# A change to a kernel

A Trainium2 kernel in raw Bass. Each change is traced through the code before it is run; then its result is given, and at the end why.

## The inputs

From the reference program:

~~~python
D_MODEL = 1024
BATCH = 1
SEQ = 256
DEPTH = 4
DEC_BATCH = 1
DEC_SEQ = 64
PAST_LEN = 128
CHUNK = 64
N_MIXERS = 3
N_A = (DEPTH + 2) // 3
N_B = (DEPTH + 1) // 3
N_C = DEPTH // 3
NORM_EPS = 1e-6
ROPE_THETA = 500000.0
Q_BLOCK = 128
A_HEADS = 16
A_HEAD_DIM = 64
A_KV_HEADS = 2
A_ROT = A_HEAD_DIM // 4
IDX_HEADS = 8
IDX_DIM = 64
IDX_ROT = IDX_DIM // 4
TOPK_MAX = 256
A_O_Q = A_HEADS * A_HEAD_DIM
A_O_K = A_O_Q + A_KV_HEADS * A_HEAD_DIM
A_O_V = A_O_K + A_KV_HEADS * A_HEAD_DIM
A_O_QI = A_O_V + IDX_HEADS * IDX_DIM
A_O_KI = A_O_QI + IDX_DIM
A_IN = A_O_KI + IDX_HEADS
B_HEAD_DIM = 64
B_HEADS = D_MODEL // B_HEAD_DIM
B_DECAY_LORA = 64
B_ICL_LORA = 64
B_GATE_LORA = 128
B_GN_EPS = 64e-5
C_HEADS = 16
C_NOPE = 64
C_ROPE = 32
C_V = 64
C_Q_RANK = 512
C_KV_RANK = 256
C_IN = C_Q_RANK + C_KV_RANK + C_ROPE
D_FF = 2816
CONV_W = 3
kernel_name = 'hybrid_dsa_rwkv7_mla_convffn_step'
F32 = jnp.float32
~~~

The reference program's inputs, by name, type and shape:

~~~text
x_prompt: float32 [1, 256, 1024]
x_sample: float32 [1, 64, 1024]
cache_a_k: float32 [2, 1, 128, 2, 64]
cache_a_v: float32 [2, 1, 128, 2, 64]
cache_a_idx: float32 [2, 1, 128, 64]
state_b_wkv: float32 [1, 1, 16, 64, 64]
state_b_shift: float32 [1, 1, 1024]
cache_c_latent: float32 [1, 1, 128, 256]
cache_c_rope: float32 [1, 1, 128, 32]
state_ffn_conv: float32 [4, 1, 2, 5632]
n_mix: float32 [4, 1024]
n_ffn: float32 [4, 1024]
n_final: float32 [1024]
a_w_in: float32 [2, 1024, 1864]
a_w_out: float32 [2, 1024, 1024]
b_mu: float32 [1, 6, 1024]
b_w_rkv: float32 [1, 3, 1024, 1024]
b_w0: float32 [1, 1024]
b_w1: float32 [1, 1024, 64]
b_w2: float32 [1, 64, 1024]
b_a0: float32 [1, 1024]
b_a1: float32 [1, 1024, 64]
b_a2: float32 [1, 64, 1024]
b_g1: float32 [1, 1024, 128]
b_g2: float32 [1, 128, 1024]
b_k_k: float32 [1, 1024]
b_k_a: float32 [1, 1024]
b_r_k: float32 [1, 16, 64]
b_ln_w: float32 [1, 1024]
b_ln_b: float32 [1, 1024]
b_w_out: float32 [1, 1024, 1024]
c_w_in: float32 [1, 1024, 800]
c_g_q: float32 [1, 512]
c_g_kv: float32 [1, 256]
c_w_uq: float32 [1, 512, 1536]
c_w_ukv: float32 [1, 256, 2048]
c_w_out: float32 [1, 1024, 1024]
f_w_up: float32 [4, 1024, 5632]
f_w_conv: float32 [4, 3, 5632]
f_b_conv: float32 [4, 5632]
f_w_down: float32 [4, 2816, 1024]
~~~

## The kernel

This version passes the check below. Parts that the changes do not touch are left out, as marked.

~~~python
from contextlib import ExitStack
import numpy as np
import concourse.bass as bass
from concourse import mybir
F32 = mybir.dt.float32
F32R = mybir.dt.float32r
ALU = mybir.AluOpType
ACT = mybir.ActivationFunctionType
D, KD = 1024, 8
SEQ, DEC, PAST = 256, 64, 128
T = DEC + SEQ
KEYS = PAST + T
# ... lines 13 to 16 left out
PAIRS = 8
# ... lines 18 to 115 left out
def build(nc, i_, o_):
# ... lines 117 to 170 left out
    with ExitStack() as ctx:
        base = [-(-nc.sbuf_base // 64) * 64]
        def at(name, shape, dt, offset):
            return nc.alloc_sbuf_tensor_at(name, shape, dt, offset=offset)
# ... lines 175 to 208 left out
        over = base[0]
# ... lines 210 to 237 left out
        sums = take("sums", [128, 3, 8])
# ... lines 239 to 274 left out
        CQ = take("CQ", [128, 6, T])
        LATF = take("LATF", [128, 2, KEYS])
        LATH, LATL = (take(nm, [128, 2, KEYS], F32R) for nm in ("LATH", "LATL"))
        take = region(over)
# ... lines 279 to 286 left out
        over_s = over + 7 * size([128, KD, T])
# ... lines 288 to 290 left out
        LTg = at("LTg", [128, T], F32, rms_at)
# ... lines 292 to 295 left out
        TK = at("TK", [128, 2, T], F32, rms_at)
        L1 = at("L1", [128, KD, 256], F32, over_s + size([128, KD, T]))
        L1X = at("L1X", [128, KD, 128], F32, over_s)
        L2 = at("L2", [128, 2, D], F32, over_s - size([128, KD, T]))
        XH2 = at("XH2", [128, KD, T], F32R, over_s - size([128, KD, T]))
        XL2 = at("XL2", [128, KD, T], F32R, over_s)
        def chunk_parts(name, address):
            return at(name, [128, PAIRS, CHUNK], F32, address)
# ... lines 304 to 318 stand in the diff
        lw_at = over + 7 * size([128, KD, T])
        state_s, state_p, YC, YS, YN = (chunk_parts(nm, lw_at + PART_B * z)
                                        for z, nm in enumerate(("state_s", "state_p", "YC", "YS", "YN")))
        YH = at("YH", [128, KD, T], F32R, over + 3 * size([128, KD, T]))
        YL = at("YL", [128, KD, T], F32R, over + 4 * size([128, KD, T]))
        take = region(over + 9 * size([128, KD, T]) + size([128, T]) + size([128, KD, 5]) + size([128, KD]) + size([128, 16]) + size([16, 128]))
        ysum, vsum, yroot, yinv = (take(nm, [128, KD]) for nm in ("ysum", "vsum", "yroot", "yinv"))
# ... lines 326 to 335 left out
        (tile_evac, perm_done, cos_done, rope_done, turned, turned_in, dots_done, relu_done, score_done,
         mask_done, mask_copied, picked, first_sample) = map(sem, ("tile_evac perm_done cos_done rope_done turned turned_in dots_done "
# ... lines 338 to 349 left out
        norm_of, k_ = {}, 1
# ... lines 351 to 380 left out
        (state_in, rec_begun, rec_pe, rec_act, rec_dve, kb_done, p0_done, iqt_done, y_sq, y_var, y_root, y_normed, y_parts) = map(
            sem, "state_in rec_begun rec_pe rec_act rec_dve kb_done p0_done iqt_done y_sq y_var y_root y_normed y_parts".split())
# ... lines 383 to 387 left out
        CHUNKS = 5
        PREP = ("J0", "J1", "J2", "J3", "T0", "T1", "vt0", "vt1")
        PE_ORDER = [(nm, 0) for nm in ("s0", "m") + PREP]
        for c in range(CHUNKS):
            d, e, last = c - 1, c + 1, c + 1 == CHUNKS
            PE_ORDER += [("m2", c), ("m2T", c)]
            PE_ORDER += [("p2", c)]
            PE_ORDER += [("yt", d - 1)] if d > 0 else []
            PE_ORDER += [("m4", c)]
            PE_ORDER += [("x1", d)] if c else []
            PE_ORDER += [("m4T", c), ("p4", c)]
            PE_ORDER += [("u1", d)] if c else []
            PE_ORDER += [("m8", c)]
            PE_ORDER += [("u2", d)] if c else [(nm, e) for nm in PREP[:4]]
            PE_ORDER += [("p8", c)]
            PE_ORDER += [("u3", d)] if c else [(nm, e) for nm in PREP[4:]]
            PE_ORDER += [("qT", c), ("q", c) if last else ("m", e)]
            PE_ORDER += [("z", d), ("y", d)] if c else []
            PE_ORDER += [(nm, e) for nm in PREP] if c and not last else []
            PE_ORDER += [("rhs", c)] if not last else []
            PE_ORDER += [("zt", d)] if c == 1 else []
        c = CHUNKS - 1
        PE_ORDER += [("q2", c), ("rhs", c), ("h", c), ("x1", c), ("yt", c - 1), ("u3", c), ("y", c), ("z", c), ("yt", c), ("zt", c)]
        ON_DVE = ("m", "J0", "J1", "J2", "J3", "p2", "p4", "p8", "h", "u1", "u2", "u3", "z", "y", "yt")
        TOKENS = ((slice(0, 64), slice(64, 128)), (slice(64, 128), slice(0, 64)))
        BEGUN = {(nm, d): 2 * z + y + 1 for z, d in enumerate(d for d in range(CHUNKS) if d != 1) for y, nm in enumerate(("rhs", "y"))}
        PE_AT = {key: z + 1 for z, key in enumerate(PE_ORDER)}
        DVE_AT = {key: z + 1 for z, key in enumerate(key for key in PE_ORDER if key[0] in ON_DVE)}
        ACT_AT = {key: z + 1 for z, key in enumerate(key for key in PE_ORDER if key[0] not in ON_DVE)}
        MIX_BANKS = [(PE_AT[nm, CHUNKS - 1] - 1) % 8 for nm in ("h", "x1")]
        def bank_of(name, c):
# ... lines 419 to 424 stand in the diff
            else:
                eng.wait_ge(rec_act, ACT_AT[name, c])
        def over_pairs(name):
            return C(name).rearrange("p (o n) -> p o n", o=1).to_broadcast([128, PAIRS, CHUNK])
        def over_rows(t):
            return t.rearrange("p (q o) -> p q o", o=1).to_broadcast([128, PAIRS, CHUNK])
# ... lines 431 to 438 left out
        def _(sp):
            g0 = slice(VOFF["n_mix"], VOFF["n_mix"] + 8)
            sp.dma_start(V[:, g0], i_["vec"][:, g0]).then_inc(first_in, 16)
            first = raw[0][:, 0:2048].rearrange("p (k w) -> p k w", w=256)
            for half, done in enumerate((first_raw, w_raw[0])):
                k_ = slice(4 * half, 4 * half + 4)
                sp.dma_start(first[:, k_, :], slabs[0].loads[0][1][:, k_, :]).then_inc(done, 16)
            def load(n, f=None, i=None):
                s = slabs[n]
                for dst, src in s.loads:
                    sp.dma_start(raw[n % 2][:, 0:s.kt * s.w].rearrange("p (k w) -> p k w", w=s.w)[:, :, dst:dst + src.shape[2]],
# ... lines 450 to 458 left out
            def low_rank_weights():
                sp.wait_ge(x_done, 8 * xs_of[norm_of[1, "mix"]] + 8)
                for dst, src in ((L2[0:64, 0, :], i_["b_w2"][0]), (L2[64:128, 0, :], i_["b_a2"][0]), (L2[:, 1, :], i_["b_g2"][0])):
                    sp.dma_start(dst, src).then_inc(lora_in, 16)
            n = 1
            while n < N:
                s = slabs[n]
                if s.kind == "up":
                    layer = s.layer
                    w = i_["f_w_up"][layer]
                    with sp.Fori(0, NF // 2) as i:
                        for j in range(2):
                            wait_free(i * 2 + (n + j))
                            dst = raw[(n + j) % 2][:, 0:2048].rearrange("p (k w) -> p k w", w=256)
                            for h in range(2):
                                src = w[:, bass.ds((i * 2 + j) * 128 + h * DFF, 128)].rearrange("(k p) n -> p k n", p=128)
                                sp.dma_start(dst[:, :, h * 128:h * 128 + 128], src).then_inc(w_raw[(n + j) % 2], 16)
# ... lines 476 to 478 left out
                else:
                    wait_free(n)
                    if s.kind == "out" and s.layer == 1 and s.idx == 0:
                        sp.wait_ge(rec_pe, PE_AT["q", CHUNKS - 1])
# ... lines 483 to 495 left out
        r_, e_, q_ = 0, 0, 0
# ... lines 497 to 508 left out
        def _(pool):
            chain = Chain(pool, pool_c)
            stores = [0]
            def store(dst, src):
                pool.dma_start(dst, src).then_inc(stored, 16)
# ... lines 514 to 516 left out
            def squares(j, n_tiles=8):
                for k in range(n_tiles):
# ... lines 519 to 524 left out
                    else:
                        pool.wait_ge(ssq_done, c - 1)
                        pool.tensor_tensor(ssq[:, :], ssq[:, :], sq[:, (c - 1) % 2, :], ALU.add).then_inc(ssq_done, 1)
            squares(0)
            def split_lo(n, first, end):
# ... lines 530 to 532 left out
                for part in range(first, end):
                    c_ = slice(w_ * part, w_ * part + w_)
                    ins = pool.tensor_tensor(lo[n % 2][:, c_], raw[n % 2][:, c_], hi[n % 2][:, c_].bitcast(F32), ALU.subtract)
# ... lines 536 to 545 left out
            def rope_sum(q, sin, dst, rows=128):
                c_, s_ = qcos[0:rows, q % 2, :], qsin[0:rows, q % 2, :]
# ... lines 548 to 550 left out
                pool.tensor_tensor(dst, c_, s_, ALU.add).then_inc(rope_done, 1)
            def ffn(layer):
# ... lines 553 to 563 left out
                def step(f, j, first):
# ... lines 565 to 569 left out
                    for c, n_ in ((0, 64), (64, SEQ)):
                        cols_ = slice(c + 2 + 2 * (c > 0), c + 2 + 2 * (c > 0) + n_)
                        ins = pool.tensor_tensor(upad[:, j, :, cols_], upad[:, j, :, cols_],
# ... lines 573 to 586 left out
            def pool_rwkv(layer):
                s0 = first_slab[layer, "mix"]
                pool.wait_ge(shift_out, 1)
                for z, name in enumerate(("b_shift_sample", "b_shift_prompt")):
# ... lines 591 to 605 left out
                def side_by_side(c):
                    if c:
                        pool.wait_ge(rec_pe, PE_AT["T1", c - 1])
                    cols_ = slice(64 * c, 64 * c + 64)
                    for e, (writes, keys_) in enumerate(TOKENS):
                        r_ = slice(64 * e, 64 * e + 64)
                        pool.tensor_copy(KB[r_, :, keys_], K[r_, :, cols_])
                        ins = pool.tensor_copy(KB[r_, :, writes], A[r_, :, cols_])
                    ins.then_inc(kb_done, 1)
                def inverse_begun(c):
# ... lines 616 to 624 stand in the diff
                        pool.dma_start(dst[e], src[64 * e:64 * e + 64, :, :]).then_inc(s_, 16)
                pool.wait_ge(mx_done, KD)
                pool.wait_ge(mm_done, done_after[s0 + 11])
                side_by_side(0)
                inverse_begun(0)
                side_by_side(1)
                for c in range(CHUNKS - 1):
                    inverse_begun(c + 1)
                    if c + 2 < CHUNKS:
                        side_by_side(c + 2)
                    if c == 1:
                        taken(pool, "zt", 0)
                        state_out("b_wkv_sample", state_s, state_stored)
                taken(pool, "qT", CHUNKS - 1)
                pool.tensor_tensor(IQT[:, :, :], N2[:, :, :], over_pairs("eye"), ALU.add).then_inc(iqt_done, 1)
                taken(pool, "zt", CHUNKS - 1)
                state_out("b_wkv_prompt", state_p, stored)
                stores[0] += 2
            def pool_mla(layer):
                E, Rb, Q = E0[layer], R0[layer], Q0[layer]
                pool.wait_ge(x_done, 8 * xs_of[norm_of[layer, "mix"]] + 8)
                pool.dma_start(LATF[:, :, 0:PAST], i_["cache_c_latent"].rearrange("(k p) n -> p k n", p=128)).then_inc(cache_in, 16)
                pool.dma_start(KC[64:96, :, 0:PAST], i_["cache_c_rope"]).then_inc(cache_in, 16)
                squares(norm_of[layer, "ckv"], 2)
# ... lines 649 to 666 left out
                def pair_sum(p, cosines=4, sines=4):
# ... lines 668 to 671 left out
                    for h in (2 * p, 2 * p + 1):
                        at_ = slice(32 * (h % 4), 32 * (h % 4) + 32)
                        pool.tensor_tensor(QT[64:96, p % 2, h % 2, :], QC[at_, p // 2, :], QS[at_, p // 2, :], ALU.add).then_inc(head_roped, 1)
# ... lines 675 to 688 left out
            for layer in range(DEPTH):
                mixer, inst = layer % 3, layer // 3
                if mixer == 0:
# ... lines 692 to 715 left out
                    c_, s_ = qcos[0:64, r4 % 2, :], qsin[0:64, r4 % 2, :]
# ... lines 717 to 720 left out
                    pool.tensor_tensor(KIT[0:64, new], c_, s_, ALU.add).then_inc(rope_done, 1)
# ... lines 722 to 772 left out
        def _(pe):
# ... lines 774 to 822 left out
            def values(q, vals):
# ... lines 824 to 837 left out
                for e in range(2):
                    vs = vals(e)[1]
                    last = pe.matmul(outs[e][:, 0:64], vs, PT[0:64, 896 + 64 * e:960 + 64 * e], start=False, stop=True,
                                     skip_group_check=True)
# ... lines 842 to 882 left out
            def ffn(layer):
# ... lines 884 to 921 left out
                def row_sums():
# ... lines 923 to 927 left out
                    for z, c in enumerate(spans):
                        ins = pe.matmul(psum[7][:, z:z + 1], sq[:, (norm_base[norm_final] + 7) % 2, c], ones[:, 0:1], start=False, stop=True,
                                        skip_group_check=True)
# ... lines 931 to 1077 left out
            def pe_rwkv(layer):
# ... lines 1079 to 1099 left out
                def lora_rows(m):
# ... lines 1101 to 1106 left out
                    for a in range(3):
                        r_ = (slice(0, 64), slice(64, 128), slice(0, 128))[a]
# ... lines 1109 to 1147 left out
                HALF = (slice(0, 64), slice(64, 128))
                def bank_free(name, c):
                    z = PE_AT[name, c] - 1
                    if z >= 8:
                        taken(pe, *PE_ORDER[z - 8])
                    return bank_of(name, c)
                def col(q):
                    return slice(64 * q, 64 * q + 64)
                def heads_of(name, c, lhs, rhs, opens=True, closes=True):
                    out = bank_free(name, c) if opens else bank_of(name, c)
                    for q in range(PAIRS):
                        for e, r_ in enumerate(HALF):
                            last = pe.matmul(out[r_, col(q)], lhs(e, r_, q), rhs(e, r_, q), start=opens and (closes or q == 0),
                                             stop=closes, skip_group_check=True)
# ... lines 1162 to 1167 stand in the diff
                        for r_ in HALF:
                            last = pe.matmul(out[r_, col(q)], src[r_, q, :], ident[r_, r_], start=True, stop=True, skip_group_check=True)
                    last.then_inc(rec_pe, 1)
                def of(t, c):
                    return t[:, :, 64 * c:64 * c + 64]
                def key_products(c):
                    heads("m", c, of(MX, c), of(A, c))
# ... lines 1175 to 1184 stand in the diff
                        out = [bank_free(f"J{2 * g + e}", c) for e in range(2)]
                        for q in range(4 * g, 4 * g + 4):
                            for e, r_ in enumerate(HALF):
                                last = pe.matmul(out[e][:, 128 * (q % 4):128 * (q % 4) + 128].rearrange("p (a n) -> p a n", a=2),
                                                 KB[r_, q, :], AR[r_, :, q, 64 * c:64 * c + 64],
                                                 start=True, stop=True, skip_group_check=True)
                                if q % 4 == 3:
                                    last.then_inc(rec_pe, 1)
                def turns(c):
                    out = [bank_free(f"T{e}", c) for e in range(2)]
                    for q in range(PAIRS):
                        for e, r_ in enumerate(HALF):
                            last = pe.transpose(out[e][:, col(q)], KB[r_, q, :], ident[r_, r_])
                            if q == PAIRS - 1:
                                last.then_inc(rec_pe, 1)
                    out = [bank_free(f"vt{e}", c) for e in range(2)]
                    for q in range(PAIRS):
                        for e, r_ in enumerate(HALF):
                            last = pe.transpose(out[e][0:64, col(q)], VV[r_, q, 64 * c:64 * c + 64], ident[r_, r_])
                            if q == PAIRS - 1:
                                last.then_inc(rec_pe, 1)
                def right_values(c, opens):
                    taken(pe, "J3", c)
                    taken(pe, "vt1", c)
                    out, par = bank_free("rhs", c) if opens else bank_of("rhs", c), c % 2
# ... lines 1210 to 1212 left out
                    for q in range(PAIRS):
                        for e, r_ in enumerate(HALF):
                            keys_ = TOKENS[e][1]
                            last = pe.matmul(out[r_, col(q)], JJ[par][keys_, e, q, 0:64], UV[par][keys_, e, q, :],
                                             start=opens and (closes or q == 0), stop=closes, skip_group_check=True)
                    last.then_inc(rec_pe if closes else rec_begun, 1)
                def right_state(c, opens):
                    taken(pe, "z" if c else "s0", max(c - 1, 0))
                    if not opens:
                        pe.wait_ge(rec_begun, BEGUN["rhs", c])
# ... lines 1223 to 1229 stand in the diff
                        taken(pe, "qT", c)
                        heads(name, c, TQ[c % 2], X1)
                    else:
                        taken(pe, {"u2": "u1", "u3": "u2"}[name], c)
                        heads(name, c, TQ[c % 2], RH)
                def last_u(c):
                    taken(pe, "x1", c)
                    taken(pe, "h", c)
                    heads("u3", c, HT, X1)
                def rows_begun(c):
                    if c != 1:
                        heads("y", c, of(R, c), Z[c % 2], closes=False)
                def state_product(c):
                    taken(pe, "u3", c)
                    taken(pe, "T1", c)
                    if c == CHUNKS - 1:
                        pe.wait_ge(u_copied, 1)
                    par = c % 2
                    out = bank_free("z", c)
                    for q in range(PAIRS):
                        for e, r_ in enumerate(HALF):
                            last = pe.matmul(out[r_, col(q)], KBt[par][:, e, q, :], UV[par][:, e, q, :], start=True, stop=True,
                                             skip_group_check=True)
                    last.then_inc(rec_pe, 1)
                def rows_product(c):
                    taken(pe, "u3", c)
                    if c == CHUNKS - 1:
                        pe.wait_ge(u_copied, 1)
                    par = c % 2
                    if c != 1:
                        pe.wait_ge(rec_begun, BEGUN["y", c])
                        out = bank_of("y", c)
                    else:
                        out = bank_free("y", c)
                    for q in range(PAIRS):
                        for e, r_ in enumerate(HALF):
                            last = pe.matmul(out[r_, col(q)], JJ[par][:, e, q, 64:128], UV[par][:, e, q, :], start=(c == 1), stop=True,
                                             skip_group_check=True)
                    last.then_inc(rec_pe, 1)
                def state_turn(c):
                    taken(pe, "z", c)
# ... lines 1271 to 1280 left out
                pe.wait_ge(mx_done, KD)
                key_products(0)
                pe.wait_ge(bonus_out, KD)
                joint(0)
                turns(0)
                for c in range(CHUNKS):
# ... lines 1287 to 1324 stand in the diff
                        state_product(d)
                        rows_product(d)
                    if c and not last:
                        joint(c + 1)
                        turns(c + 1)
                    state_first = c != 1 and not last
                    if state_first:
                        right_state(c, True)
                    right_values(c, not state_first)
                    if c == 1:
                        state_turn(0)
                c = CHUNKS - 1
                taken(pe, "qT", c)
                taken(pe, "q", c)
                heads("q2", c, N2, N3)
                right_state(c, False)
                taken(pe, "q2", c)
                pe.wait_ge(iqt_done, 1)
                heads("h", c, N1, IQT)
                step_x1(c)
                rows_turn(c - 1)
                last_u(c)
                rows_begun(c)
                rows_product(c)
                state_product(c)
                n, before, last_ = first_slab[layer, "out"], slice(0, CHUNK * c), slice(CHUNK * c, T)
                def out_part(m, part, w_, cols_, first=False, closes=False):
                    for k in range(KD):
                        last = pe.matmul(psum[MIX_BANKS[m]][:, cols_], w_[:, k, 128 * m:128 * m + 128], part[:, k, cols_],
                                         start=first and k == 0, stop=closes and k == KD - 1, skip_group_check=True)
# ... lines 1355 to 1358 left out
                taken(pe, "h", c)
                taken(pe, "x1", c)
# ... lines 1361 to 1368 left out
                pe.wait_ge(yh_parts, CHUNKS)
                for m in range(2):
                    out_part(m, YH, wh, last_)
                pe.wait_ge(y_parts, CHUNKS)
# ... lines 1373 to 1460 left out
        def _(act):
# ... lines 1462 to 1486 left out
            for j in range(4):
                k_ = slice(2 * j, 2 * j + 2)
                act.dma_start(xT[:, k_, :], i_["x"][:, k_, :]).then_inc(x_in[j - 1] if j else first_in, 16)
# ... lines 1490 to 1520 left out
            def pt_copy(q):
# ... lines 1522 to 1525 left out
                act.copy(PT[0:64, 896:1024], psum[7][0:64, 384:512]).then_inc(pt_act, 1)
            def out_hi(q, p):
                act.wait_ge(pv_done, q + 1)
                act.copy(OH[:, p, :], psum[2][:, 0:T]).then_inc(oh_done, 1)
# ... lines 1530 to 1538 left out
            def ffn(layer):
# ... lines 1540 to 1586 left out
                def rows_copy(m, j):
                    act.wait_ge(y_turned, m + 1)
                    c_ = bass.ds(m * 128, 128)
                    act.copy(yrows[0:64, 0, c_], psum[j][0:64, 0:128])
                    act.copy(yrows[:, 1:3, c_], psum[j][:, 128:384].rearrange("p (z q) -> p z q", z=2)).then_inc(y_copied, 1)
# ... lines 1592 to 1607 left out
                act.copy(uout[0:88, :, :], psum[6][0:88, 0:256].rearrange("p (z q) -> p z q", z=2)).then_inc(ust_copied, 1)
# ... lines 1609 to 1641 left out
            def dsa(layer):
# ... lines 1643 to 1645 left out
                done = done_after[s0 - 1] if s0 else 0
                def evac(t):
                    if t in firsts and (layer or t):
                        split_hi(s0 + firsts[t] + 1)
                    if t == (1 if layer else 3):
                        root(norm_of[layer, "mix"])
                    act.wait_ge(mm_done, done + t + 1)
                    if t == 6:
                        dst = VTf[:, :]
                    else:
                        r = Rb + A_ROPE.index(t)
                        if r >= 2:
                            act.wait_ge(swap_done, r - 1)
                            act.wait_ge(cos_done, r - 1)
                        dst = qraw[:, r % 2, :]
                    act.activation(dst, psum[q_bank(t)][:, 0:T], ACT.Copy, scale=-1.0 if t >= 7 else 1.0).then_inc(tile_evac, 1)
# ... lines 1662 to 1708 left out
            def act_rwkv(layer):
                s0 = first_slab[layer, "mix"]
                done = done_after[s0 - 1]
                split_hi(s0 + 1)
                def high(j, k):
                    act.wait_ge(mix_raw, KD * j + k + 1)
                    act.copy((XH, XH2, XH)[j][:, k, :], xn[:, k % 2, :]).then_inc(mix_hi, 1)
# ... lines 1716 to 1718 left out
                def middle(a):
                    r_ = (slice(0, 64), slice(64, 128), slice(0, 128))[a]
# ... lines 1721 to 1723 left out
                def lora_rows(m):
                    for a in range(3):
# ... lines 1726 to 1729 left out
                        else:
                            act.copy(G[:, m, :], ps).then_inc(lora_evac, 1)
                def tile(i):
                    act.wait_ge(mm_done, done + i + 1)
                    act.copy((K, R, VV)[i // 8][:, i % 8, :], psum[i % 2][:, 0:T]).then_inc(rkv_evac, 1)
# ... lines 1735 to 1755 left out
                act.copy(shot[:, :], psum[3][0:16, 0:128]).then_inc(shift_out, 1)
# ... lines 1757 to 1812 left out
                gated = 0
                for i in range(20, 24):
                    tile(i)
                    while gated < i - 18:
                        gate_scale(gated)
                        gated += 1
# ... lines 1819 to 1824 stand in the diff
                def y_roots(c):
                    act.wait_ge(y_var, c + 1)
                    act.activation(yroot[:, :], vsum[:, :], ACT.Sqrt, bias=C("eps")[:, 1:2], scale=1.0 / 64).then_inc(y_root, 1)
                def evac_part(name, c, dst, rows):
                    act.wait_ge(rec_pe, PE_AT[name, c])
                    act.copy(dst, bank(name, c)[rows, :, :]).then_inc(rec_act, 1)
                def turned_parts(c):
                    for e in range(2):
                        evac_part(f"T{e}", c, KBt[c % 2][:, e, :, :], slice(0, 128))
                    for e in range(2):
                        evac_part(f"vt{e}", c, UV[c % 2][TOKENS[e][1], e, :, :], slice(0, 64))
                act.wait_ge(keys_done, KD)
                evac("s0", 0, Z[0])
                turned_parts(0)
                for c in range(CHUNKS):
# ... lines 1840 to 1855 stand in the diff
                    if last:
                        evac("q", c, N3)
                        evac("q2", c, N1)
                    if c:
                        y_squares(d)
                    if c and not last:
                        turned_parts(c + 1)
                    if not last:
                        evac("rhs", c, RH)
                    if c == 1:
                        evac("zt", 0, state_s)
                c = CHUNKS - 1
                evac("rhs", c, RH)
                y_roots(c - 1)
                evac("x1", c, X1)
                split_hi(first_slab[layer, "out"])
                act.wait_ge(rec_pe, PE_AT["u3", c])
                act.copy(UV[c % 2][TOKENS[0][0], 0, :, :], bank("u3", c)[0:64, :, :]).then_inc(u_copied, 1)
                y_squares(c)
                y_roots(c)
                evac("zt", c, state_p)
                mixer_out(layer)
            def act_mla(layer):
                s0 = first_slab[layer, "mix"]
                E, Rb, Q = E0[layer], R0[layer], Q0[layer]
                done = done_after[s0 - 1]
                nq, nkv = norm_of[layer, "cq"], norm_of[layer, "ckv"]
                def evac(e_, dst, rows, cols_, b):
                    act.wait_ge(mm_done, done + e_ + 1)
                    act.copy(dst, psum[b][0:rows, 0:cols_]).then_inc(tile_evac, 1)
# ... lines 1886 to 1896 left out
                def pair_evac(e_, b, dst0, dst1, cols_):
                    act.wait_ge(mm_done, done + e_ + 1)
                    act.copy(dst0, psum[b][0:64, 0:cols_])
                    act.copy(dst1, psum[b][64:128, 0:cols_]).then_inc(tile_evac, 1)
# ... lines 1901 to 1947 left out
        def _(dve):
# ... lines 1949 to 2014 left out
            def mixer_out(layer, split=0):
                s0 = first_slab[layer, "out"]
                for m in range(KD):
# ... lines 2018 to 2021 left out
                    dve.tensor_tensor(xT[:, m, :], xT[:, m, :], psum[bank_][:, 0:T], ALU.add).then_inc(x_done, 1)
# ... lines 2023 to 2025 left out
            def ffn(layer):
# ... lines 2027 to 2039 left out
                def step(f, j, n_later, hi_count, first):
# ... lines 2041 to 2045 left out
                    for tap in (1, 0):
                        w_ = VOFF["f_w_conv"] + (layer * 3 + tap) * 44
                        for h in range(2):
                            if tap == 0:
                                dve.wait_ge(ffn_step, (f + F0) * 6 + 1 + h)
                            dve.scalar_tensor_tensor(out=conv[:, j, h, :], in0=upad[:, j, h, tap:tap + TG],
                                                     scalar=V[:, bass.ds(f + (w_ + NF * h), 1)], in1=conv[:, j, h, :],
                                                     op0=ALU.mult, op1=ALU.add).then_inc(ffn_step, 1)
# ... lines 2054 to 2063 left out
                def down(m, k, hi_count, mm_count):
# ... lines 2065 to 2072 left out
                    dve.tensor_tensor(x[:, 64:T], x[:, 64:T], ps[:, 66:TG], ALU.add).then_inc(x_done, 1)
# ... lines 2074 to 2090 left out
            def dsa(layer):
# ... lines 2092 to 2108 left out
                for h in range(8):
# ... lines 2110 to 2112 left out
                    for z, n_, a, b in parts:
# ... lines 2114 to 2116 left out
                        else:
                            ins = dve.scalar_tensor_tensor(out=SC[0:n_, a:b], in0=relu[0:n_, h % 2, a:b], scalar=w_,
# ... lines 2119 to 2163 left out
            def dve_rwkv(layer):
# ... lines 2165 to 2167 left out
                def normed(z):
                    k_ = slice(4 * z, 4 * z + 4)
                    for k in range(4 * z, 4 * z + 4):
                        ins = dve.scalar_tensor_tensor(out=HN[:, k, :], in0=xT[:, k, :], scalar=gain(GAIN[j], k), in1=rstd[:, :],
# ... lines 2172 to 2176 left out
                    dve.tensor_scalar(XX[:, k_, 64], HN[:, k_, 64], -1.0, None, ALU.mult).then_inc(lora_mix, 1)
# ... lines 2178 to 2221 left out
                def decays(first, end):
                    for k in range(first, end):
                        dve.tensor_tensor_scan(HN[:, k, :], C("scan_keep"), LW[:, k, :], 0.0, ALU.mult, ALU.add).then_inc(cc_done, 1)
# ... lines 2225 to 2247 left out
                def bonus(m):
# ... lines 2249 to 2251 left out
                    dve.scalar_tensor_tensor(out=XX[:, m, :], in0=XX[:, m, :], scalar=vcol("b_ln_b", m), in1=G[:, m, :],
                                             op0=ALU.add, op1=ALU.mult).then_inc(bonus_out, 1)
# ... lines 2254 to 2276 left out
                    if m + 2 < KD:
                        keys_and_rows(m + 2)
                def done(ins):
                    ins.then_inc(rec_dve, 1)
                def ready(name, c):
                    dve.wait_ge(rec_pe, PE_AT[name, c])
# ... lines 2283 to 2288 stand in the diff
                    done(dve.tensor_tensor(Mo[:, :, :], b_, over_pairs("m_off"), ALU.mult))
                def state_step(c):
                    b_, new = ready("z", c), Z[(c + 1) % 2]
                    end = over_rows(Dend[:, :, c])
                    if c == 1:
                        done(dve.tensor_tensor(new[:, :, :], b_, end, ALU.mult))
                    else:
                        chain(dve.tensor_tensor(new[:, :, :], b_, Z[c % 2][:, :, :], ALU.add))
                        done(dve.tensor_tensor(new[:, :, :], new[:, :, :], end, ALU.mult))
                def centre(c):
                    b_ = ready("y", c)
                    chain(dve.tensor_reduce(ysum[:, :], b_, mybir.AxisListType.X, ALU.add))
                    done(dve.scalar_tensor_tensor(out=YC[:, :, :], in0=over_rows(ysum[:, :]), scalar=-1.0 / 64, in1=b_,
                                                  op0=ALU.mult, op1=ALU.add))
                def variance(c):
                    dve.wait_ge(y_sq, c + 1)
                    dve.tensor_reduce(vsum[:, :], YS[:, :, :], mybir.AxisListType.X, ALU.add).then_inc(y_var, 1)
# ... lines 2306 to 2309 left out
                def gated_first(c, rows):
                    cols_ = slice(64 * c, 64 * c + 64)
                    done(dve.tensor_tensor(rows[:, :, :], ready("yt", c), G[:, :, cols_], ALU.mult))
                def gated_high(c, rows):
                    cols_ = slice(64 * c, 64 * c + 64)
                    dve.wait_ge(rec_dve, DVE_AT["yt", c])
                    chain(dve.tensor_tensor(rows[:, :, :], rows[:, :, :], XX[:, :, cols_], ALU.add))
                    dve.tensor_copy(YH[:, :, cols_], rows[:, :, :]).then_inc(yh_parts, 1)
                def gated_low(c, rows):
                    cols_ = slice(64 * c, 64 * c + 64)
                    dve.wait_ge(yh_parts, c + 1)
                    dve.tensor_tensor(YL[:, :, cols_], rows[:, :, :], YH[:, :, cols_].bitcast(F32), ALU.subtract).then_inc(y_parts, 1)
                def joint(c):
                    masks = [C(f"joint{e}").rearrange("p (o n) -> p o n", o=1).to_broadcast([128, 4, 128]) for e in range(2)]
                    for g in range(2):
                        for e in range(2):
                            name = f"J{2 * g + e}"
                            dve.wait_ge(rec_pe, PE_AT[name, c])
                            done(dve.tensor_tensor(JJ[c % 2][:, e, 4 * g:4 * g + 4, :], bank_of(name, c)[:, :].rearrange("p (q n) -> p q n", q=4),
                                                   masks[e], ALU.mult))
                def u_sum(c):
                    for e in range(2):
                        r_ = slice(64 * e, 64 * e + 64)
                        ins = dve.tensor_tensor(UV[c % 2][r_, e, :, :], ready("u3", c)[r_, :, :], X1[r_, :, :], ALU.add)
                    done(ins)
                off_and_on(0)
                joint(0)
                for c in range(CHUNKS):
# ... lines 2338 to 2358 stand in the diff
                        off_and_on(c + 1)
                    if c:
                        state_step(d)
                        centre(d)
                    if c and more:
                        joint(c + 1)
                    if c:
                        variance(d)
                c = CHUNKS - 1
                dve.wait_ge(iqt_done, 1)
                added("h", c, HT, IQT)
                normalise(c - 1)
                gated_first(c - 1, RH)
                done(dve.tensor_copy(UV[c % 2][TOKENS[1][0], 1, :, :], ready("u3", c)[64:128, :, :]))
                gated_high(c - 1, RH)
                centre(c)
                gated_low(c - 1, RH)
# ... lines 2376 to 2383 left out
            def dve_mla(layer):
# ... lines 2385 to 2400 left out
                for t in range(7):
                    dve.wait_ge(mm_done, done_after[s0 - 1] + t + 1)
                    m = 96 if t == 2 else 128
                    dst = CQ[:, 4 + t, :] if t < 2 else CQ[:, t - 3, :] if t > 2 else qraw[0:96, Rb % 2, :]
                    dve.tensor_tensor(dst, psum[0 if t % 2 == 0 else 2][0:m, 0:T], rstd[0:m, :], ALU.mult).then_inc(tile_evac, 1)
# ... lines 2406 to 2415 left out
                dve.tensor_tensor(KPE[:, :], qcos[0:96, Rb % 2, :], qsin[0:96, Rb % 2, :], ALU.add).then_inc(rope_done, 1)
# ... lines 2417 to 2477 left out
def kernel(**inputs):
# ... lines 2479 to 2488 left out
    for name in (name for name in _NAMES if name not in VOFF):
        a = np.ascontiguousarray(laid[name] if name in laid else inputs[name])
        arrays[f"in_{name}"] = a
        ins[name] = nc.dram_tensor(f"in_{name}", a.shape, F32, kind="ExternalInput").ap()
    rows = np.concatenate([inputs["x_sample"][0], inputs["x_prompt"][0]])
    turned = np.ascontiguousarray(rows.reshape(T, KD, 128).transpose(2, 1, 0))
    for name, table in (("const", constants()), ("vec", vectors(inputs)), ("x", turned)):
        arrays[f"in_{name}"] = table
        ins[name] = nc.dram_tensor(f"in_{name}", table.shape, F32, kind="ExternalInput").ap()
# ... lines 2498 to 2502 left out
    return tuple(x for name, _ in _OUTS for x in (returned(got[name], ROWS_OF[name]) if name in ROWS_OF else (got[name],)))
~~~

## The check

Each version is built for the chip and then run in the instruction-level simulator with its race detector on. The run must end, and the outputs must be finite and agree with the reference within bounds. A version can fail by a data race, a semaphore race, a deadlock, NaN or inf, wrong values, a read of memory that it has not written, or a refusal by the build. The simulator fills memory that was never written with NaN and refuses most reads of bytes that still belong to an earlier tile.

## Change 1, to the kernel above

~~~diff
--- before.py
+++ after.py
@@ -304,15 +304,21 @@
         OUT0 = first_slab[1, "out"] % 2
         SLOT_B, PART_B = 4 * SLOT, 2048
         early, late = raw_at + SLOT_B * OUT0, raw_at + SLOT_B * (1 - OUT0)
-        MT, Md, Mo, P0 = (chunk_parts(nm, early + PART_B * z) for z, nm in enumerate(("MT", "Md", "Mo", "P0")))
+        BLOCK = 32
+        def block_parts(name, address):
+            return at(name, [128, PAIRS, BLOCK], F32, address)
+        Md, Mo = (chunk_parts(nm, early + PART_B * z) for z, nm in ((1, "Md"), (2, "Mo")))
+        D4T, D4, P0 = (block_parts(nm, early + PART_B * z) for z, nm in ((0, "D4T"), (1, "D4"), (3, "P0")))
         N1, N2, N3, IQT = (chunk_parts(nm, late + PART_B * z) for z, nm in enumerate(("N1", "N2", "N3", "IQT")))
+        D2, D2T, P2 = (block_parts(nm, late + PART_B * z) for z, nm in enumerate(("D2", "D2T", "P2")))
         spots = [[raw_at + SLOT_B * (2 * part + (OUT0 if odd else 1 - OUT0)) for part in (1, 2)] for odd in range(2)]
         JJ = [at(f"JJ{par}", [128, 2, PAIRS, 2 * CHUNK], F32, spots[par][0]) for par in range(2)]
         KBt = [at(f"KBt{par}", [128, 2, PAIRS, CHUNK], F32, spots[par][1]) for par in range(2)]
         UV = [at(f"UV{par}", [128, 2, PAIRS, CHUNK], F32, spots[par][1] + 2 * PART_B) for par in range(2)]
         KB = at("KB", [128, PAIRS, 2 * CHUNK], F32, x_at + PART_B)
         SSi = chunk_parts("SSi", sq_at)
-        RH, X1, DT, Z0, Z1 = (chunk_parts(nm, over + PART_B * z) for z, nm in enumerate(("RH", "X1", "DT", "Z0", "Z1")))
+        RH, X1, Z0, Z1 = (chunk_parts(nm, over + PART_B * z) for z, nm in ((0, "RH"), (1, "X1"), (3, "Z0"), (4, "Z1")))
+        DT = block_parts("DT", over + PART_B * 2)
         HT = chunk_parts("HT", x_at)
         TQ = [IQT, HT]
         Z = [Z0, Z1]
@@ -419,6 +425,9 @@
             return psum[(PE_AT[name, c] - 1) % 8]
         def bank(name, c):
             return bank_of(name, c)[:, :].rearrange("p (q n) -> p q n", q=PAIRS)
+        def block_bank(name, c):
+            return bank_of(name, c)[:, 0:PAIRS * BLOCK].rearrange("p (q n) -> p q n", q=PAIRS)
+        BLOCKS = [(g // 2, g % 2, slice(BLOCK * g, BLOCK * g + BLOCK), slice(BLOCK * (g % 2), BLOCK * (g % 2) + BLOCK)) for g in range(4)]
         def taken(eng, name, c):
             if name in ON_DVE:
                 eng.wait_ge(rec_dve, DVE_AT[name, c])
@@ -616,9 +625,9 @@
                     taken(pool, "J3", c)
                     if c:
                         taken(pool, "p8", c - 1)
-                    for e in range(2):
-                        r_ = slice(64 * e, 64 * e + 64)
-                        pool.tensor_tensor(P0[r_, :, :], JJ[c % 2][r_, e, :, 0:64], over_pairs("eye")[r_, :, :], ALU.add).then_inc(p0_done, 1)
+                    for g, (e, _, r_, c_) in enumerate(BLOCKS):
+                        pool.tensor_tensor(P0[r_, :, :], JJ[c % 2][r_, e, :, c_], over_pairs("eye")[r_, :, c_], ALU.add).then_inc(p0_done, 1)
+                        pool.wait_ge(p0_done, 4 * c + g + 1)
                 def state_out(name, src, s_):
                     dst = o_[name][0, 0].rearrange("(q e) i j -> e i q j", e=2)
                     for e in range(2):
@@ -1162,6 +1171,30 @@
                     last.then_inc(rec_pe if closes else rec_begun, 1)
                 def heads(name, c, lhs, rhs, opens=True, closes=True):
                     heads_of(name, c, lambda e, r_, q: lhs[r_, q, :], lambda e, r_, q: rhs[r_, q, :], opens, closes)
+                def blocks_of(name, c, lhs, rhs):
+                    out = bank_free(name, c)
+                    for q in range(PAIRS):
+                        for e, _, r_, c_ in BLOCKS:
+                            last = pe.matmul(out[r_, BLOCK * q:BLOCK * q + BLOCK], lhs(e, r_, c_, q), rhs(e, r_, c_, q), start=True, stop=True,
+                                             skip_group_check=True)
+                    last.then_inc(rec_pe, 1)
+                def blocks(name, c, lhs, rhs):
+                    blocks_of(name, c, lambda e, r_, c_, q: lhs[r_, q, :], lambda e, r_, c_, q: rhs[r_, q, :])
+                def inverse_on(name, c, rhs):
+                    out = bank_free(name, c)
+                    for q in range(PAIRS):
+                        for _, _, r_, _ in BLOCKS:
+                            last = pe.matmul(out[r_, col(q)], DT[r_, q, :], rhs[r_, q, :], start=True, stop=True, skip_group_check=True)
+                    last.then_inc(rec_pe, 1)
+                def correction_turned(c):
+                    out = bank_free("qT", c)
+                    for b in range(2):
+                        for q in range(PAIRS):
+                            for e, r_ in enumerate(HALF):
+                                k_ = slice(64 * e + BLOCK * b, 64 * e + BLOCK * b + BLOCK)
+                                last = pe.matmul(out[r_, 64 * q + BLOCK * b:64 * q + BLOCK * b + BLOCK], Mo[k_, q, :], DT[k_, q, :],
+                                                 start=True, stop=True, skip_group_check=True)
+                    last.then_inc(rec_pe, 1)
                 def turn_heads(name, c, src):
                     out = bank_free(name, c)
                     for q in range(PAIRS):
@@ -1175,10 +1208,10 @@
                 def squares_of(c):
                     pe.wait_ge(md_done, c + 1)
                     taken(pe, "J3", c)
-                    turned = lambda e, r_, q: JJ[c % 2][r_, e, q, 0:64]
-                    plain_ = lambda e, r_, q: Md[r_, q, :]
-                    heads_of("m2", c, turned, plain_)
-                    heads_of("m2T", c, plain_, turned)
+                    turned = lambda e, r_, c_, q: JJ[c % 2][r_, e, q, c_]
+                    plain_ = lambda e, r_, c_, q: Md[r_, q, c_]
+                    blocks_of("m2", c, turned, plain_)
+                    blocks_of("m2T", c, plain_, turned)
                 def joint(c):
                     pe.wait_ge(kb_done, c + 1)
                     for g in range(2):
@@ -1223,7 +1256,7 @@
                     heads("rhs", c, of(MX, c), Z[c % 2], opens=opens, closes=not opens)
                 def step_x1(c):
                     taken(pe, "rhs", c)
-                    heads("x1", c, DT, RH)
+                    inverse_on("x1", c, RH)
                 def step_u(name, c):
                     if name == "u1":
                         taken(pe, "x1", c)
@@ -1287,38 +1320,38 @@
                     d, last = c - 1, c + 1 == CHUNKS
                     squares_of(c)
                     taken(pe, "m2", c)
-                    pe.wait_ge(p0_done, 2 * c + 2)
-                    heads("p2", c, N1, P0)
+                    pe.wait_ge(p0_done, 4 * c + 4)
+                    blocks("p2", c, D2, P0)
                     if d > 0:
                         rows_turn(d - 1)
                     taken(pe, "m2T", c)
-                    heads("m4", c, N2, N1)
+                    blocks("m4", c, D2T, D2)
                     if c:
                         step_x1(d)
-                    heads("m4T", c, N1, N2)
+                    blocks("m4T", c, D2, D2T)
                     taken(pe, "p2", c)
                     taken(pe, "m4", c)
-                    heads("p4", c, Md, N3)
+                    blocks("p4", c, D4, P2)
                     if c:
                         step_u("u1", d)
                     taken(pe, "m4T", c)
-                    heads("m8", c, MT, Md)
+                    blocks("m8", c, D4T, D4)
                     if c:
                         step_u("u2", d)
                     else:
                         joint(1)
                     taken(pe, "p4", c)
                     taken(pe, "m8", c)
-                    heads("p8", c, N1, P0)
+                    blocks("p8", c, D2, P0)
                     if c:
                         rows_begun(d)
                         step_u("u3", d)
                     else:
                         turns(1)
                     taken(pe, "p8", c)
-                    heads("qT", c, Mo, DT)
+                    correction_turned(c)
                     if last:
-                        heads("q", c, DT, Mo)
+                        inverse_on("q", c, Mo)
                     else:
                         key_products(c + 1)
                     if c:
@@ -1819,6 +1852,9 @@
                 def evac(name, c, dst):
                     act.wait_ge(rec_pe, PE_AT[name, c])
                     act.copy(dst[:, :, :], bank(name, c)).then_inc(rec_act, 1)
+                def evac_blocks(name, c, dst):
+                    act.wait_ge(rec_pe, PE_AT[name, c])
+                    act.copy(dst[:, :, :], block_bank(name, c)).then_inc(rec_act, 1)
                 def y_squares(c):
                     taken(act, "y", c)
                     act.activation(YS[:, :, :], YC[:, :, :], ACT.Square).then_inc(y_sq, 1)
@@ -1840,16 +1876,16 @@
                     d, last = c - 1, c + 1 == CHUNKS
                     if d > 0:
                         y_roots(d - 1)
-                    evac("m2", c, N1)
-                    evac("m2T", c, N2)
-                    evac("m4", c, Md)
+                    evac_blocks("m2", c, D2)
+                    evac_blocks("m2T", c, D2T)
+                    evac_blocks("m4", c, D4)
                     if c:
                         evac("x1", d, X1)
-                    evac("m4T", c, MT)
+                    evac_blocks("m4T", c, D4T)
                     if not c:
                         for m in range(5, KD):
                             gate_scale(m)
-                    evac("m8", c, N1)
+                    evac_blocks("m8", c, D2)
                     if not c:
                         turned_parts(1)
                     evac("qT", c, N2 if last else TQ[c % 2])
@@ -2283,6 +2319,9 @@
                     return bank(name, c)
                 def added(name, c, dst, old):
                     done(dve.tensor_tensor(dst[:, :, :], ready(name, c), old[:, :, :], ALU.add))
+                def added_blocks(name, c, dst, old):
+                    dve.wait_ge(rec_pe, PE_AT[name, c])
+                    done(dve.tensor_tensor(dst[:, :, :], block_bank(name, c), old[:, :, :], ALU.add))
                 def off_and_on(c):
                     b_ = ready("m", c)
                     dve.tensor_tensor(Md[:, :, :], b_, over_pairs("m_diag"), ALU.mult).then_inc(md_done, 1)
@@ -2338,21 +2377,21 @@
                     more, d = c + 1 < CHUNKS, c - 1
                     if d > 0:
                         normalise(d - 1)
-                    dve.wait_ge(p0_done, 2 * c + 2)
-                    added("p2", c, N3, P0)
+                    dve.wait_ge(p0_done, 4 * c + 4)
+                    added_blocks("p2", c, P2, P0)
                     if d == 1:
                         dve.wait_ge(gate_done, KD)
                     if d > 0:
                         gated_first(d - 1, YS)
                         gated_high(d - 1, YS)
                         gated_low(d - 1, YS)
-                    added("p4", c, P0, N3)
+                    added_blocks("p4", c, P0, P2)
                     if c:
                         added("u1", d, RH, X1)
                         added("u2", d, RH, X1)
                     else:
                         joint(1)
-                    added("p8", c, DT, P0)
+                    added_blocks("p8", c, DT, P0)
                     if c:
                         u_sum(d)
                     if more:
~~~

### Trace

1. The hunks, in order.
- Allocation: `BLOCK = 32`; new `[128, 8, 32]` fp32 tensors `D4T`, `D4`, `P0` at `early` parts 0, 1, 3; `D2`, `D2T`, `P2` at `late` parts 0, 1, 2; `MT` goes.
- `DT` becomes `[128, 8, 32]` at `over + 4096`; `RH`, `X1`, `Z0`, `Z1` keep parts 0, 1, 3, 4.
- `block_bank` views columns 0:256 of a bank; `BLOCKS` lists four 32-partition ranges.
- Pool `inverse_begun`: four writes of `P0`, four increments of `p0_done`, a wait after each.
- PE: new `blocks_of`, `blocks`, `inverse_on`, `correction_turned`.
- PE `squares_of` uses 32×32 blocks; `step_x1` uses `inverse_on`.
- PE loop: wait `4 * c + 4`, renamed operands, new `qT` and `q`.
- ACT: `evac_blocks` into `D2`, `D2T`, `D4`, `D4T`.
- DVE: `added_blocks` into `P2`, `P0`, `DT`; wait `4 * c + 4`.

2. Space. A block tensor takes 8 × 32 × 4 = 1024 bytes per partition inside a 2048-byte part that existed before. Nothing grows.

3. `BLOCKS` by hand, as (e, b, r_, c_): (0, 0, 0:32, 0:32), (0, 1, 32:64, 32:64), (1, 0, 64:96, 0:32), (1, 1, 96:128, 32:64). These are the diagonal 32×32 blocks of each head's 64×64 matrix.

4. `p0_done`. Do the counts meet? Chunk 0 raises it to 1, 2, 3, 4, each followed by Pool's wait for `4 * c + g + 1`, the same number. PE and DVE wait for 4. Chunk 2 gives 9 to 12 against 12; chunk 4 gives 17 to 20 against 20. Only Pool increments, one instruction at a time, so each value has one source. The rewrite of `P0` for chunk c stays behind `taken(pool, "p8", c - 1)`, the DVE add that last reads `P0`, which itself follows PE's `p8`.

5. `rec_pe`, `rec_act`, `rec_dve`. `blocks_of`, `inverse_on` and `correction_turned` each end in one `last.then_inc(rec_pe, 1)`, replacing one closing `heads` call. The Trainium skill, "TensorE: Matmul & The Clock Gate", states that matmuls start and end in program order, so the increment on the last covers the earlier ones. `evac_blocks` and `added_blocks` add one each. `PE_AT`, `ACT_AT` and `DVE_AT` still match, and `bank_free` is kept in all three functions.

6. Aliases: is each name written before it is read, and after the previous tenant's last read?
- `D4` over `Md`: `evac_blocks("m4", c, D4)` waits for PE's `m4`, which follows `m2` and `m2T`, the readers of `Md`. DVE rewrites all of `Md` in `off_and_on(c + 1)` after `ready("m", c + 1)`, later on PE than `p4` and `m8`, the readers of `D4`.
- `D2`: written by the `m2` copy, read after `taken(pe, "m2", c)`; rewritten by the `m8` copy after `p2`, `m4`, `m4T`; read after `taken(pe, "m8", c)`.
- `D2T`, `D4T`: read after `taken(pe, "m2T", c)` and `taken(pe, "m4T", c)`.
- `P2`: written by DVE's `p2` add, read by PE after `taken(pe, "p2", c)`. DVE's own read in the `p4` add waits for PE's `p4`, which waited for that write.
- Last chunk: `N2`, `N3`, `N1` are written whole by `evac("qT")`, `evac("q")`, `evac("q2")` before `q2` and `h` read them. The write of `N3` follows PE's `q`, after `taken(pe, "p4", c)`, so DVE has finished with `P2`.
- `DT`: written by the `p8` add, read after `taken(pe, "p8", c)`; `x1` of chunk d precedes `p8` of chunk d + 1 on PE.
Every alias is closed by a printed wait.

7. PSUM coverage. `blocks_of` writes all 128 partitions × columns 0:256, exactly what `block_bank` reads. `inverse_on` writes 4 × 32 partitions × `col(q)`, the whole 512 columns. `correction_turned` writes columns 64q + 32b to 64q + 32b + 32 for both halves, again the whole bank. Every matmul has `start=True, stop=True`, so cleared written-bits harm no open sum.

8. Values. `qT` was `Mo.T @ DT` over 64 rows. With `DT` block diagonal, columns 32b:32b+32 depend only on rows `k_`, which is `Mo[k_, q, :].T @ DT[k_, q, :]`, shape 64 × 32, matching the output slice. `x1` and `q` split the same way by output rows. This needs `m_diag` to be zero outside the 32-blocks; the constants are left out.

9. Operand placement. In `blocks_of` and `inverse_on` both inputs start at partition 32g and the output starts at 32g, giving tiles (0,0), (32,32), (64,64), (96,96). The TensorE page cited above allows positions 0, 32, 64 and 96 taken from the operands' start partitions. Do these row tiles collide in their shared bank? Each row tile g writes only quadrant g. The Trainium skill, "PSUM — Partial Sum Buffer", measures the collision of two row tiles for one bank × quadrant. It also quotes the vendor's wider wording, the same bank, so disjoint quadrants are the milder case and leave a small doubt. Pool's operands at partitions 32 and 96 share one range `r_` for inputs and output, all in SBUF.

10. `correction_turned(0)` by hand. Do two row tiles write one bank × quadrant unordered?
- b = 0, q = 0, e = 0: `k_` = 0:32, output partitions 0:64, columns 0:32. Row tile 0, quadrants 0 and 1.
- b = 0, q = 0, e = 1: `k_` = 64:96, output 64:128. Row tile 64, quadrants 2 and 3.
- b = 0, q = 7: the same tiles, columns 448:480.
- b = 1, q = 0, e = 0: `k_` = 32:64, output 0:64, columns 32:64. Row tile 32, quadrants 0 and 1.
- b = 1, q = 0, e = 1: `k_` = 96:128, output 64:128. Row tile 96, quadrants 2 and 3.
All 32 matmuls go to the single `out = bank_free("qT", c)`. Matmul 15 (row tile 0) and matmul 17 (row tile 32) write quadrants 0 and 1 of that bank; matmuls 16 and 18 do the same on quadrants 2 and 3 from row tiles 64 and 96. Between the b = 0 and b = 1 loops there is no increment and no wait; the only `then_inc` is on matmul 32.

11. Does program order close step 10? It orders starts and ends, but matmuls in different row groups run concurrently, a few nanoseconds apart, so matmul 17 can write while matmul 15 still streams. The PSUM page says that different row tiles may not access one bank at the same time, that software must synchronise them, and that such writes of one tiling mode into one bank × quadrant raise the collision error at four or more columns. These have 32 columns, and disjoint columns do not help. Putting b outermost reduces the changes of row tile per quadrant to one, without ordering that one. The existing `joint` and `turns`, whose two row tiles write the same partitions, take a separate bank per `e`; `correction_turned` takes one bank. The missing order is present on every schedule, first in chunk 0.

12. Weighing. Counts, aliases, coverage and shapes close, so no deadlock, unwritten read or NaN is expected before `qT` of chunk 0. A refusal of the 32-row tiles by the build would come earlier, but no printed line or skill rule demands one. A mismatch of the masks would show only in the final values. The fault expected first is the PSUM bank conflict in `correction_turned(0)` between row tiles 0 and 32 on the `qT` bank, which the race detector should report as a data race.

Verdict before the run: it fails with a data race (chance of passing: 27 in 100).

### Result

The version failed with a data race.

~~~text
PsumBankConflict: PSUM bank conflict (core 0): PE WRITE(bank2) and the earlier PE WRITE(bank2) both use PSUM bank 2, partitions 0-31, and nothing orders them: the earlier instruction is PE instruction #3395 and engine PE is only synchronized with PE instructions through #3348. PSUM collision: two Tensor Engine matmuls from different row tiles (stationary operands at SBUF partitions 0 and 32, tiling mode 32x64) write the same PSUM bank quadrant (partitions 0-63 and 0-63) without ordering. The PE array runs different row tiles of one tiling mode concurrently; on trn2 this is NRT error 1004 (PSUM_COLLISION) at 4 or more fp32 columns per matmul and silently wrong sums at 1-2 columns.
Prior Instruction I-4562 :  PE Matmult out=[dt.float32@bank2_set+448:[[512, 64], [1, 32]]] in=[dt.float32@DT_157_set+224:[[256, 32], [1, 32]], dt.float32@Mo_134_set+448:[[512, 32], [1, 64]]] start_tensor_calc=True stop_tensor_calc=True tile_size=(32, 64) tile_position=(0, 0) 
Current Instruction I-4564 :  PE Matmult out=[dt.float32@bank2_set+32:[[512, 64], [1, 32]]] in=[dt.float32@DT_157_set+8192:[[256, 32], [1, 32]], dt.float32@Mo_134_set+16384:[[512, 32], [1, 64]]] start_tensor_calc=True stop_tensor_calc=True tile_size=(32, 64) tile_position=(32, 0) 
~~~

## Trying a fix

Steps 10 and 11 found it. Prior I-4562 is matmul 15 of `correction_turned(0)`: `DT` at partition 0, `bank2_set+448`. Current I-4564 is matmul 17: `DT_157_set+8192`, row tile 32, `bank2_set+32`. Both write 64 partitions; PE is synchronized only through #3348, before #3395. The b passes need a completion wait.

~~~diff
--- before.py
+++ after.py
@@ -385,6 +385,6 @@
         (mx_done, lora_mix, mix_raw, mix_hi, cc_done, decay_done, kk_sq, hs_done, hs_root, hs_inv, fanned, kk_used, gain_done, keys_done, bonus_in, bonus_out) = map(
             sem, "mx_done lora_mix mix_raw mix_hi cc_done decay_done kk_sq hs_done hs_root hs_inv fanned kk_used gain_done keys_done bonus_in bonus_out".split())
-        (state_in, rec_begun, rec_pe, rec_act, rec_dve, kb_done, p0_done, iqt_done, y_sq, y_var, y_root, y_normed, y_parts) = map(
-            sem, "state_in rec_begun rec_pe rec_act rec_dve kb_done p0_done iqt_done y_sq y_var y_root y_normed y_parts".split())
+        (state_in, rec_begun, rec_pe, rec_act, rec_dve, kb_done, p0_done, iqt_done, y_sq, y_var, y_root, y_normed, y_parts, qt_begun) = map(
+            sem, "state_in rec_begun rec_pe rec_act rec_dve kb_done p0_done iqt_done y_sq y_var y_root y_normed y_parts qt_begun".split())
         state_stored, gate_done, u_copied = sem("state_stored"), sem("gate_done"), sem("u_copied")
         md_done, yh_parts = sem("md_done"), sem("yh_parts")
@@ -1195,4 +1195,7 @@
                                 last = pe.matmul(out[r_, 64 * q + BLOCK * b:64 * q + BLOCK * b + BLOCK], Mo[k_, q, :], DT[k_, q, :],
                                                  start=True, stop=True, skip_group_check=True)
+                        if b == 0:
+                            last.then_inc(qt_begun, 1)
+                            pe.wait_ge(qt_begun, c + 1)
                     last.then_inc(rec_pe, 1)
                 def turn_heads(name, c, src):
~~~

Matmul 16 now increments `qt_begun`, and PE waits for `c + 1` before matmul 17, so row tiles 0 and 64 finish before 32 and 96 write. The next increment follows that wait, and the `rec_pe` and `rec_begun` counts stay. `blocks_of` and `inverse_on` give each row tile its own quadrant. One more semaphore is needed. The main risk is a later fault: a mask wider than 32 or a left-out use of a renamed tensor. Chance of passing: 86 in 100.

The patched version passed the check.

The patch cures the fault in the check: matmul 17 now starts only after matmul 16 has completed, and the values agree; the patched version was not run on a chip. It keeps every 32-row block product and the single `qT` bank. It gives up the overlap of the two `b` passes and takes one more semaphore. The printed `blocks_of` and `inverse_on` need no such wait.

## Why change 1 failed

The rule comes from the message and from the Trainium skill, "PSUM — Partial Sum Buffer": TensorE writes from different row tiles of one tiling mode into one bank × quadrant need software ordering; without it they raise the collision error at four or more fp32 columns per matmul, and give silently wrong sums at one or two. These have 32, so a chip would be harmed too. Before the change, `heads("qT", c, Mo, DT)` gave each half one row tile and its own quadrants.

The trace in hindsight. Steps 10 and 11 decided it, and both hold. Step 8 rested on left-out constants; the patched version keeps the block products and passed, so the values agree with the reference within the check's bounds. The message names the `qT` matmuls, which come after `m2` to `p8` of chunk 0, so the build accepted the 32-row tiles and the checker let row tiles share a bank on disjoint quadrants. That closes the doubt of step 9 for the checker only. The second pair, row tiles 64 and 96, is not in the message; the wait on `qt_begun` orders it too.

To carry over. When a matmul's contraction is split over several row tiles while its output keeps the same partitions, list for each matmul the inputs' start partition and the bank × quadrant written. Two row tiles of one tiling mode on one bank × quadrant need separate banks or quadrants, or an order between them, such as a wait or an explicit drain, even at disjoint columns.
